# A change to a kernel

A Trainium2 kernel in raw Bass. Each change is traced through the code before it is run; then its result is given, and at the end why.

## The inputs

From the reference program:

~~~python
D_MODEL = 1024
BATCH = 1
SEQ = 256
DEPTH = 1
DEC_BATCH = 8
DEC_SEQ = 16
PAST_LEN = 128
CHUNK = 64
Q_BLOCK = 128
N_MEM = 256
H_R = 4
DK_R = 64
DV_R = 128
ROPE_BASE = 10000.0
H_F = 8
D_F = 64
H_M = 4
D_M = 128
N_BRANCH = 3
N_GROUPS = 4
E_PER_GROUP = 8
D_EXPERT = 256
TOP_K = 2
EPS = 1e-6
RQK_W = H_R * DK_R
RV_W = H_R * DV_R
FOX_W = H_F * D_F
MEM_W = H_M * D_M
GATE_W = N_BRANCH * D_MODEL
SPLIT_SIZES = (RQK_W, RQK_W, RV_W, RV_W, FOX_W, FOX_W, FOX_W, H_F, MEM_W, GATE_W)
SPLIT_POINTS = tuple(sum(SPLIT_SIZES[:i + 1]) for i in range(len(SPLIT_SIZES) - 1))
N_IN = sum(SPLIT_SIZES)
kernel_name = 'hybrid_retention_fox_hmoe_stream_step'
F32 = jnp.float32
~~~

The reference program's inputs, by name, type and shape:

~~~text
x_prompt: float32 [1, 256, 1024]
x_sample: float32 [8, 16, 1024]
state_ret: float32 [1, 8, 4, 64, 128]
cache_fox_k: float32 [1, 8, 128, 8, 64]
cache_fox_v: float32 [1, 8, 128, 8, 64]
cache_fox_logf: float32 [1, 8, 128, 8]
cache_mem_k: float32 [1, 8, 256, 4, 128]
cache_mem_v: float32 [1, 8, 256, 4, 128]
mem_prompt: float32 [1, 256, 1024]
g_norm1: float32 [1, 1024]
w_in: float32 [1, 1024, 6664]
b_forget: float32 [1, 8]
g_fox_q: float32 [1, 64]
g_fox_k: float32 [1, 64]
g_mem_q: float32 [1, 128]
g_mem_in: float32 [1, 1024]
w_mem_kv: float32 [1, 1024, 1024]
g_mem_k: float32 [1, 128]
g_ret_out: float32 [1, 128]
w_br_ret: float32 [1, 512, 1024]
w_br_fox: float32 [1, 512, 1024]
w_br_mem: float32 [1, 512, 1024]
w_out: float32 [1, 1024, 1024]
g_norm2: float32 [1, 1024]
w_route_group: float32 [1, 1024, 4]
b_route_group: float32 [1, 4]
w_route_expert: float32 [1, 1024, 32]
b_route_expert: float32 [1, 32]
w_exp_gate: float32 [1, 4, 8, 1024, 256]
w_exp_up: float32 [1, 4, 8, 1024, 256]
w_exp_down: float32 [1, 4, 8, 256, 1024]
~~~

## The kernel

This version passes the check below. Parts that the changes do not touch are left out, as marked.

~~~python
from contextlib import ExitStack
import numpy as np
import concourse.bass as bass
from concourse import mybir
ALU = mybir.AluOpType
ACT = mybir.ActivationFunctionType
F32 = mybir.dt.float32
F32R = mybir.dt.float32r
AX = mybir.AxisListType.X
P = 128
D = 1024
KT = D // P
T = 3
TOK = T * P
SEQ, NB, NI, PAST, NMEM = 256, 8, 16, 128, 256
HR, HF, HM = 4, 8, 4
NG, NE, DE = 4, 8, 256
EPS = 1e-6
BIG = 1e30
GRAN = 2 * 512
CHUNKS = ([("mem", 8, 2)] * 2 + [("in", 8, 3)] * 7 + [("gate", 8, 3)] * 6 + [("br", 4, 3)] * 6 + [("out", 8, 3)] * 2)
C_MK, C_MV, C_RQK, C_RV, C_RG, C_FQ, C_FK, C_MQ, C_FV = range(9)
C_GATE, C_BR, C_OUT = 9, 15, 21
FIRST = [sum(c[1] // 2 for c in CHUNKS[:i]) for i in range(len(CHUNKS) + 1)]
NGRAN = FIRST[-1]
RAW_SLOTS, PART_SLOTS, PIECES = 4, 3, 18
CONST = {}
_at = 0
for _name, _n in (("ident", P), ("upper", P), ("ones", P), ("ownbatch", P), ("maskwin", 240), ("upper_in_batch", P),
                  ("zeros_causal", 256), ("cos", T * 32), ("sin", T * 32), ("decay_s", HR * P), ("kdec", T * HR),
                  ("inbatch", NB), ("headsum", P), ("onehead", HF), ("rowsel", NB * HF), ("pick", NI), ("rev4", T * 4), ("rev8", T * 8)):
    CONST[_name] = (_at, _n)
    _at += _n
N_CONST = _at
CONST2 = {}
_at = 0
for _name, _n in (("before", P), ("iota1", 512), ("slot", 4), ("token_row", T), ("first_slot", T * 36), ("caps", T * 36)):
    CONST2[_name] = (_at, _n)
    _at += _n
N_CONST2 = _at
CAP = P // 2
NR = NG * NE + NG
PAIRS = NG * NE // 2
QUADS = NG * NE // 4
GAIN = {}
_at = 0
for _name, _n in (("fox_q", 64), ("fox_k", 64), ("mem_q", 128), ("mem_k", 128), ("ret", 128), ("forget", 8), ("route", 36)):
    GAIN[_name] = (_at, _n)
    _at += _n
N_GAIN = _at
def schedule():
    s = []
    ahead = 2
    for g in range(ahead + 1):
        s += [("prep_mem", 2 * g), ("prep_mem", 2 * g + 1), ("split", g)]
    s += [("prep_mem", 6), ("prep_mem", 7)]
    split = ahead + 1
    prep = {1: [("prep_x", k) for k in range(3)], 2: [("prep_x", k) for k in range(3, 6)], 3: [("prep_x", 6), ("prep_x", 7), ("prep_ff",)], 9: [("norm1",)]}
    def granule(g):
        nonlocal split
        while split < min(g + 1 + ahead, NGRAN):
            s.append(("split", split))
            split += 1
        s.append(("k", g))
        s.extend(prep.get(g, []))
    for c in range(C_GATE):
        for g in range(FIRST[c], FIRST[c + 1]):
            granule(g)
            if g == FIRST[C_RQK] + 2:
                s += [("evac", C_MK), ("post", C_MK), ("evac", C_MV), ("post", C_MV)]
            elif g == FIRST[c] and c > C_RQK:
                s += [("evac", c - 1), ("post", c - 1)]
            if g == FIRST[C_FV] + 1:
                s.append(("forget",))
            if g == FIRST[C_FV] + 2:
                s.append(("forget_turn",))
    s.append(("evac", C_GATE - 1))
    s.append(("post", C_GATE - 1))
    pairs = [[("foxp", hp * 2 + hl, t) for hl in range(2)] for t in range(2) for hp in range(4)]
    pairs += [[("memp", h, t) for t in range(2)] for h in range(HM)]
    units = pairs[0] + pairs[1]
    for j, pair in enumerate(pairs[2:]):
        units += [("foxs", j, 0)] * (j < NB) + pair
    early = len(units)
    units += [("mems", bp, 0) for bp in range(NB // 2)]
    gates = iter(range(FIRST[C_GATE], FIRST[C_BR]))
    def gate(evacs=s):
        g = next(gates)
        granule(g)
        if g + 1 in FIRST:
            evacs.append(("evac", chunk_at[g]))
    chunk_at = [c for c in range(len(CHUNKS)) for _ in range(FIRST[c], FIRST[c + 1])]
    for i in range(20):
        s.append(("turn", i))
        if i in (4, 11, 19):
            gate()
    s.append(("decay_sums",))
    gate()
    s += [("ret_s", 0), ("ret_s", 1), ("decay_query",)]
    gate()
    s += [("ret_o", 0), ("ret_s", 2), ("ret_o", 1), ("ret_s", 3)]
    gate()
    s += [("ret_o", 2), ("ret_o", 3)]
    gate()
    s.append(("ret_norm",))
    gate()
    s += [("ret_t", h) for h in range(HR)]
    gate()
    s.append(("ret_state",))
    gate()
    def opened(i):
        s.append(("unit_S", i))
    def turned(i, two):
        s.append(("unit_p", i))
    def values(i, two):
        s.extend(("unit_v", i + x) for x in range(1 + two))
    def pair(i, before, row):
        opened(i)
        if before is not None:
            turned(before, True)
        if row is not None:
            s.append(("unit_o", row))
        s.extend(("unit_s", i + x) for x in range(2))
        s.extend(("unit_w", i + x) for x in range(2))
        gate()
        if before is not None:
            values(before, True)
    pair(0, None, None)
    pair(2, 0, None)
    foxs = [i for i, u in enumerate(units) if u[0] == "foxs"]
    for j, i in enumerate(foxs):
        opened(i)
        turned(i - 2, True)
        if j:
            s.append(("unit_o", i - 3))
        s += [("unit_s", i), ("unit_w", i)]
        if j in (3, 7):
            gate()
        g = next(gates)
        granule(g)
        values(i - 2, True)
        opened(i + 1)
        turned(i, False)
        s.extend(("unit_s", i + 1 + x) for x in range(2))
        s.extend(("unit_w", i + 1 + x) for x in range(2))
        s.append(("k2", g))
        if g + 1 in FIRST:
            s.append(("evac", chunk_at[g]))
        values(i, False)
        if 1 <= j < 5:
            s.append(("parts", j - 1))
    n = early
    assert foxs[-1] == n - 7
    pair(n - 4, n - 6, n - 7)
    pair(n - 2, n - 4, None)
    s += [("parts", 4), ("parts", 5)]
    assert next(gates, None) is None
    def merge(g):
        s.append(("merge", chunk_at[g]))
    r = FIRST[C_BR]
    s += [("mem_caches",), ("unit_p", n - 2), ("parts", 6), ("parts", 7), ("gates", 0)]
    granule(r)
    s += [("unit_v", n - 2), ("unit_v", n - 1), ("gates", 1)]
    granule(r + 1)
    merge(r + 1)
    s += [("gates", 2), ("gates", 3), ("gates", 4), ("gates", 5), ("unit_S", n), ("unit_s", n)]
    granule(r + 2)
    s += [("unit_w", n), ("unit_S", n + 1), ("unit_s", n + 1)]
    granule(r + 3)
    merge(r + 3)
    s += [("unit_p", n), ("unit_w", n + 1), ("unit_S", n + 2), ("unit_s", n + 2), ("unit_v", n)]
    granule(r + 4)
    s += [("unit_o", n), ("unit_p", n + 1), ("unit_w", n + 2), ("unit_S", n + 3), ("unit_s", n + 3), ("unit_v", n + 1)]
    granule(r + 5)
    s += [("unit_w", n + 3)]
    merge(r + 5)
    s += [("unit_o", n + 1), ("unit_p", n + 2), ("unit_v", n + 2), ("unit_p", n + 3), ("unit_o", n + 2), ("unit_v", n + 3), ("unit_o", n + 3)]
    s += [("attention_done",)] + [("parts", j) for j in range(8, 12)]
    c = C_BR + 4
    granule(FIRST[c] - 2)
    granule(FIRST[c] - 1)
    s.append(("merge", c - 1))
    granule(FIRST[c])
    granule(FIRST[c] + 1)
    s.append(("merge", c))
    granule(FIRST[c + 1])
    s.append(("turn_merged", 0))
    granule(FIRST[c + 1] + 1)
    s.append(("merge", c + 1))
    a, b = FIRST[C_OUT], FIRST[C_OUT + 1]
    granule(a)
    granule(a + 1)
    s.append(("turn_merged", 1))
    granule(a + 2)
    granule(a + 3)
    s.append(("residual", 0))
    granule(b)
    s.append(("squares2", 0))
    granule(b + 1)
    s.append(("turn_x2", 0))
    granule(b + 2)
    s += [("x_parts", 0), ("logits", 0)]
    granule(b + 3)
    s += [("residual", 1), ("squares2", 1), ("turn_x2", 1), ("norm2",), ("logits", 1), ("x_parts", 1), ("route",)]
    return s, units
def moe_schedule():
    s = []
    held = {}
    def plain(what, a, j=0):
        s.append((what, a, j, None, None))
    def step(what, a, j, bank):
        s.append((what, a, j, bank, held.get(bank)))
        held[bank] = (what, a, j)
    plain("pick_group", 0)
    plain("best", 0, 0)
    plain("info", 0)
    plain("best", 0, 1)
    step("compact", 0, 0, 0)
    step("compact", 0, 1, 1)
    s.append(("compact_low", 0, 0, 0, None))
    plain("slots", 0)
    plain("info", 1)
    plain("pick_half", 0, 0)
    s.append(("compact_low", 0, 1, 1, None))
    for j in range(2):
        step("gather_half", 0, j, 5 + j)
    plain("pick_half", 0, 1)
    plain("weights", 0)
    for p in range(PAIRS):
        g, pl = divmod(p, 4)
        more = g + 1 < NG
        step("gu", p, 0, 2 + p % 2)
        if p == 0:
            plain("info", 2)
            for j in range(2):
                step("gather_half", 1, j, 5 + j)
            step("rows", 0, 0, 7)
        plain("slot_weight", p)
        if pl == 0:
            plain("pick", 2 * g + 1)
            if more:
                plain("pick_group", g + 1)
        plain("gu_rest", p)
        if p:
            plain("y_out", p - 1)
            plain("back", p - 1)
        if pl == 2 and more:
            plain("split_rows", g + 1)
        plain("silu", p)
        plain("h", p)
        ring = [7, 2 + (p + 1) % 2]
        def ring_step(what, a, j):
            step(what, a, j, ring[0])
            ring.reverse()
        gathers = pl < 2 or more
        if gathers:
            q = 2 * g + 1 + pl // 2
            outs = []
# ... lines 259 to 290 left out
def program(nc, io):
    steps, units = schedule()
    moe = moe_schedule()
    NU = len(units)
    ctx = ExitStack()
    with ctx:
        base = (nc.sbuf_base + 31) // 32 * 32
        def at(name, shape, offset, dt=F32):
            return nc.alloc_sbuf_tensor_at(name, shape, dt, offset=base + offset)
        def sem(name):
            return ctx.enter_context(nc.semaphore(name))
        KB = 1024
# ... lines 303 to 319 left out
        def cst(name):
            a, n = CONST[name]
            return const[:, a:a + n]
        def gn(name):
            a, n = GAIN[name]
            return gain[:, a:a + n]
        used = [0]
        def sm(n):
            a = used[0]
            used[0] += n
            assert used[0] <= 560
            return small[:, a:a + n]
# ... lines 332 to 374 left out
        NF_ROWS = P
# ... lines 376 to 414 left out
        NRT = 1344
# ... lines 416 to 439 left out
        def cst2(name):
            a, n = CONST2[name]
            return const2[:, a:a + n]
        x2_kept = nc.dram_tensor("x2_kept", [P, T, D], F32, kind="Internal").ap()
        ps = ctx.enter_context(nc.psum_tensor("banks", [P, 8, 512], F32))
# ... lines 445 to 452 left out
        u_s, u_max, u_exp, u_p, u_T, u_Te, u_v, u_oe = (sem(n) for n in ("u_s", "u_max", "u_exp", "u_p", "u_T", "u_Te", "u_v", "u_oe"))
# ... lines 454 to 475 left out
            def __init__(self, eng, s):
                self.eng, self.s, self.n = eng, s, 0
            def __call__(self, ins):
                self.n += 1
                ins.then_inc(self.s, 1)
                self.eng.wait_ge(self.s, self.n)
        I32 = mybir.dt.int32
        def piece_of(e, part):
            return 6 * (e // 2) + 2 * part + e % 2
        def second_in(c):
            return (mem_or_second_k if c % 6 // 2 == 1 else mem_or_second_v)[c % 2]
        def wait_second(pe, c):
            pe.wait_ge(second_in(c), 80)
        def wait_piece(pe, c):
            pe.wait_ge(piece_in[c % PIECES], 16 * (c // PIECES + 1 + (c >= PIECES and c % PIECES < 2)))
        def rsqrt(dve, chain, out, x, n):
            tmp = newton[:, 0:n]
            chain(dve.tensor_scalar(tmp.bitcast(I32), x.bitcast(I32), 1, None, ALU.logical_shift_right))
            chain(dve.tensor_scalar(out.bitcast(I32), tmp.bitcast(I32), -1.0, float(0x5F3759DF), ALU.mult, ALU.add))
            for step in range(3):
                chain(dve.tensor_tensor(tmp, out, out, ALU.mult))
                chain(dve.scalar_tensor_tensor(tmp, tmp, -0.5, x, ALU.mult, ALU.mult))
                ins = dve.scalar_tensor_tensor(out, tmp, 1.5, out, ALU.add, ALU.mult)
                if step < 2:
                    chain(ins)
            return ins
        def bank_of(c, t):
            if c < C_GATE:
                return ((0, 1), (2, 3), (4, 5, 6), (7, 0, 1), (2, 3, 4), (5, 6, 7), (0, 1, 2), (3, 4, 5), (0, 1, 2))[c][t]
            if c < C_BR + 4:
                return t
            return 3 * ((c - C_BR + 1) % 2) + t
        def last_user(c, t):
            for b in range(c - 1, -1, -1):
                for u in range(CHUNKS[b][2]):
                    if bank_of(b, u) == bank_of(c, t):
                        return b, u
            return None
        def wait_bank(pe, c, t):
            if last_user(c, t) is None:
                return
            b, u = last_user(c, t)
            if b >= C_BR:
                pe.wait_ge(br_mul, 3 * (b - C_BR) + u + 1)
            elif u == CHUNKS[b][2] - 1:
                pe.wait_ge(acc_evac, b + 1)
            else:
                pe.wait_ge(tile_evac[u], b + 1 if u == 0 else b - 1)
        chunk_of = [c for c in range(len(CHUNKS)) for _ in range(FIRST[c], FIRST[c + 1])]
        Z_OF = {C_FQ: 0, C_FK: 1, C_RV: 2, C_RG: 3, C_RQK: 4, C_FV: 5, C_MQ: 6}
        GATE_SLOT = [0, 1, 6, 4, 2, 3]
        TURN_BANK = [6, 7, 6, 7, 6, 7, 3, 4]
        LOGITS = 5
        RET_O, RET_T = (6, 7, 5, 3), (4, 6, 7, 5)
        MERGED_BANK = (6, 7, 3, 4, 6, 7, 0, 1)
        turns = [(name, j) for name in ("rqk", "fq", "fk", "mq", "mk") for j in range(4)]
        GAMMA_N = [float((1.0 - 2.0 ** (-5.0 - h)) ** NI) for h in range(HR)]
        SINGLE = [u[0] != "foxp" or u[1] % 2 == 1 for u in units]
        ROWED = [u[0] in ("foxs", "mems") for u in units]
        LAST_FOX = max(j for j, u in enumerate(units) if u[0] == "foxs")
        def group_of(i):
            return sum(SINGLE[:i])
        def row_unit(i):
            return sum(ROWED[:i])
        def last_of(i):
            return SINGLE[i]
        NGROUP = group_of(NU - 1) + 1
        rqk, rv, rg, fq, fk, fv, mq = (z[:, Z_OF[c], :, :] for c in (C_RQK, C_RV, C_RG, C_FQ, C_FK, C_FV, C_MQ))
        POSTED = {C_MK: 1, C_RQK: 2, C_RG: 3, C_FQ: 4, C_FK: 5, C_MQ: 6}
        NORMS = {C_MK: (mk[:, :, :], 8, P, "mem_k", 0), C_FQ: (fq, 24, 64, "fox_q", 1), C_FK: (fk, 24, 64, "fox_k", 2), C_MQ: (mq, 12, P, "mem_q", 3)}
        last_norm = [C_MK, C_FQ, C_FK, C_MQ]
        def fox_slot(b):
            return (3, 2, 0, 1)[b % 4]
        def doubled(i):
            return units[i][0] in ("foxp", "memp")
        def keys(i):
            return P if units[i][0] == "foxp" and units[i][2] == 0 else 256
        def turn_wait(eng, j):
            eng.wait_ge(odd_turned if j % 2 else even_turned, j // 2 + 1)
        def turn_out(eng, copy, i):
            name, j = turns[i]
            eng.wait_ge(turn_ready, i + 1)
            dst = {"rqk": rqkT, "fq": fqT, "fk": fkT, "mq": mqT, "mk": mkT}[name]
            n = NMEM if name == "mk" else TOK
            scale = {"fq": 64 ** -0.5, "mq": P ** -0.5}.get(name, 1.0)
            copy(dst[:, j, :], ps[:, 3 + i % 5, 0:n], scale).then_inc(odd_turned if i % 2 else even_turned, 1)
# ... lines 562 to 568 left out
        def R(n):
            a = rt_used[0]
            rt_used[0] += n
            return rt[:, a:a + n]
# ... lines 573 to 588 left out
        def v(a, n):
            return a.rearrange("p (t n) -> p t n", t=T) if n else a
        def wide(a, n):
            return a.unsqueeze(2).to_broadcast([P, T, n])
        def first_best(dve, chain, values, n, mx, tmp, tmp_mx, onehot, rev):
            chain(dve.tensor_reduce(mx, values, AX, ALU.max))
            chain(dve.tensor_tensor(v(tmp, n), values, wide(mx, n), ALU.is_equal))
            chain(dve.tensor_tensor(v(tmp, n), v(tmp, n), v(cst(rev), n), ALU.mult))
            chain(dve.tensor_reduce(tmp_mx, v(tmp, n), AX, ALU.max))
            chain(dve.tensor_tensor(v(onehot, n), v(tmp, n), wide(tmp_mx, n), ALU.is_equal))
        def route_group(dve, chain):
            dve.wait_ge(x2t_lg_ready, KT + 1)
            L = v(r_l, 36)
# ... lines 602 to 634 left out
        def route_slots(dve, chain):
            dve.wait_ge(rank_ready, 2)
            rank = v(ps[:, 6, 0:T * NR], NR)[:, :, 0:32]
            pos = v(r_pos, NR)[:, :, 0:32]
            chain(dve.tensor_tensor(pos, rank, v(cst2("first_slot"), NR)[:, :, 0:32], ALU.add))
            chain(dve.scalar_tensor_tensor(pos, rank, float(CAP), pos, ALU.is_lt, ALU.mult))
            x3 = r_x[:, 0:64 * T].rearrange("p (t r e) -> p t r e", t=T, r=2)
            chain(dve.tensor_tensor(x3, r_member[:, :, 0:2, 0:32], pos.unsqueeze(2).to_broadcast([P, T, 2, 32]), ALU.mult))
            slots = r_slots.rearrange("p (t r) -> p t r", t=T)[:, :, 0:2]
            chain(dve.tensor_reduce(slots, x3, AX, ALU.add))
            dve.tensor_copy(info_parts[:, :, 0:2, 0], slots).then_inc(info_in, 1)
            dve.tensor_scalar(v(r_keep, NR)[:, :, 0:32], rank, float(CAP), None, ALU.is_lt)
# ... lines 647 to 657 left out
            dve.tensor_tensor(info_parts[:, :, 2:4, 1], w, info_parts[:, :, 2:4, 0].bitcast(F32), ALU.subtract).then_inc(info_in, 1)
            chain(dve.tensor_scalar(r_full[0:1, :], r_full[0:1, :], float(CAP), None, ALU.is_gt))
            dve.scalar_tensor_tensor(overflow[0:1, 0:1], r_full_g[0:1, :], float(P), r_full[0:1, :], ALU.is_gt, ALU.max).then_inc(overflow_ready, 1)
        def overflow_weights(dve, chain):
            over = r_over.rearrange("p (t n) -> p t n", t=T)
            lost = r_x[:, 0:T]
            chain(dve.tensor_scalar(over, r_keep.rearrange("p (t n) -> p t n", t=T)[:, :, 0:32], -1.0, 1.0, ALU.mult, ALU.add))
            chain(dve.tensor_scalar(lost, r_slots.rearrange("p (t r) -> p t r", t=T)[:, :, 2], 0.0, None, ALU.is_equal))
            chain(dve.tensor_tensor(over, over, lost.unsqueeze(2).to_broadcast([P, T, NG * NE]), ALU.max))
            for r, r_wr in enumerate((r_w1, r_w2)):
                m_e = r_member[:, :, r, 0:32]
                chain(dve.tensor_tensor(m_e, m_e, over, ALU.mult))
                chain(dve.tensor_tensor(m_e, m_e, r_wr.unsqueeze(2).to_broadcast([P, T, NG * NE]), ALU.mult))
            chain(dve.tensor_tensor(over, r_member[:, :, 0, 0:32], r_member[:, :, 1, 0:32], ALU.add))
        def xs_of(p, k):
            if p < 2:
                return (xs_odd if k // 4 else xs_even), 2 * p + k // 2 % 2 + 1
            return (xs_odd if k // 2 % 2 else xs_even), 2 * (p // 2) + 2 + k // 4 + 1
        def rows_of(g):
            return g + 1
        def group_of_info(i):
            return max(i - 2, 0)
        def rows_fetched(g):
            return (g + 1) // 2 if g % 2 else g // 2
        def if_overflow(eng):
            eng.wait_ge(overflow_ready, 1)
            return eng.If(eng.value_load(overflow[0:1, 0:1], min_val=0, max_val=1))
        @block.sync
        def _(sp):
            def load(dst, src, s):
                sp.dma_start(dst, src).then_inc(s, 16)
            def granule(g):
                old = g - RAW_SLOTS
                if old >= 0:
                    sp.wait_ge(lo_ready, old + 2)
                load(raw[:, g % RAW_SLOTS, :], io["wstream"][g], raw_in[g % RAW_SLOTS])
            def load_piece(c):
                pair, part, e = c // 6, c % 6 // 2, 2 * (c // 6) + c % 2
                if c >= PIECES:
                    old = c - PIECES
                    sp.wait_ge((gu_half, gu_ready, dn_ready)[old % 6 // 2], old // 6 + (1 if old % 6 // 2 else 2))
                load(piece[c % PIECES][:, :], io["wexp"][e, :, 2048 * part:2048 * part + 2048], piece_in[c % PIECES])
            def load_half(c, half):
                part, e, old = c % 6 // 2, 2 * (c // 6) + c % 2, c - PIECES
                sp.wait_ge((gu_half, gu_ready, dn_ready)[old % 6 // 2], old // 6 + (1 if old % 6 // 2 else 2))
                src = io["wexp"][e, :, 2048 * part:2048 * part + 2048]
                dst, s = piece[c % PIECES], second_in(c) if half else piece_in[c % PIECES]
                if part == 1:
                    load(dst[:, 1024 * half:1024 * half + 1024], src[:, 1024 * half:1024 * half + 1024], s)
                else:
                    cols = slice(512 * half, 512 * half + 512)
                    load(dst[:, :].rearrange("p (f d) -> p f d", f=2)[:, :, cols], src.rearrange("p (f d) -> p f d", f=2)[:, :, cols], s)
            load(gk, io["gk"], s_memT[0])
            load(memT[:, 0:2, :], io["memT"][:, 0:2, :], s_memT[0])
            load(raw[:, 0, 0:512], io["wstream"][0, :, 0:512], raw_in[0])
            load(raw[:, 0, 512:1024], io["wstream"][0, :, 512:1024], second_half_in)
            load(memT[:, 2:8, :], io["memT"][:, 2:8, :], s_memT[1])
            for g in range(1, RAW_SLOTS):
                granule(g)
            load(xT[:, :, :], io["xT"], s_xT_ffw)
            load(ffw, io["ffw"], s_xT_ffw)
            for kind, *arg in steps:
                i = arg[0] if arg else 0
                if kind == "k" and i + RAW_SLOTS < NGRAN:
                    granule(i + RAW_SLOTS)
                    early = i - FIRST[C_BR + 3] + 1
                    if early == 5:
                        sp.wait_ge(br_add, 6)
                    if 1 <= early < 6:
                        load_piece(early)
                    elif early == 6:
                        load(x2[:, :, :], io["xtok"], s_x2)
                    if i == 3:
                        load(memtok[:, :, :], io["memtok"], s_memT[1])
                    elif i == 4:
                        load(xtok[:, :, :], io["xtok"], s_xtok_gain)
                        load(gain[:, :], io["gain"], s_xtok_gain)
                    elif i == 9:
                        load(const[:, :], io["const"], s_const_logc)
                        sp.wait_ge(act_lo, 2 * KT + 1)
                        load(logc, io["logc"], s_const_logc)
                elif kind == "post" and i == C_MV:
                    sp.wait_ge(gran_used, FIRST[2])
                    sp.wait_ge(ss_ready, 5)
                    sp.wait_ge(act_lo, 17)
                    load(qtab[:, :, :], io["qtab"], s_ret_in)
                    load(dtab[:, :, :], io["dtab"], s_ret_in)
                elif kind == "forget":
                    sp.wait_ge(ff_ready, 1)
                    load(state[:, :, :, :], io["state"], s_ret_in)
                elif kind == "mem_caches":
                    sp.wait_ge(gran_used, FIRST[C_BR])
                    for b in range(4):
                        load(memk[b][:, :], io["memc"][b, :, 0:1024], memk_in[b // 2])
                    for b in range(2):
                        load(memv[b][:, :], io["memc"][b, :, 1024:2048], memv_in[b // 2])
                elif kind == "unit_v" and units[i][0] == "foxs" and units[i][1] == NB - 1:
                    sp.wait_ge(u_v, i + 1)
                    for b in range(2, 4):
                        load(memv[b][:, :], io["memc"][b, :, 1024:2048], memv_in[b // 2])
                elif kind == "unit_v" and units[i][0] == "mems" and units[i][1] < 2:
                    a = units[i][1]
                    sp.wait_ge(u_v, i + 1)
                    for b in (2 * a + 4, 2 * a + 5):
                        load(memv[b % 4][:, :], io["memc"][b, :, 1024:2048], memv_in[b // 2 % 2])
                elif kind == "unit_s" and units[i][0] == "mems" and units[i][1] < 2:
                    a = units[i][1]
                    sp.wait_ge(u_s, i + 1)
                    for b in (2 * a + 4, 2 * a + 5):
                        load(memk[b % 4][:, :], io["memc"][b, :, 0:1024], memk_in[b // 2 % 2])
                elif kind == "attention_done":
                    sp.wait_ge(u_v, NU)
                    sp.wait_ge(br_add, 3)
                    load_piece(0)
                elif kind == "residual" and i == 0:
                    sp.wait_ge(mt_ready, 8)
                    for c in range(6, 12):
                        load_piece(c)
                    sp.wait_ge(x2_ready, T)
                    sp.dma_start(io["y"][:, :, 0:512], x2[:, :, 0:512]).then_inc(s_x2, 16)
                    sp.dma_start(x2_kept[:, :, 0:512], x2[:, :, 0:512]).then_inc(s_x2, 16)
                elif kind == "residual" and i == 1:
                    sp.wait_ge(x2_ready, 2 * T)
                    sp.dma_start(io["y"][:, :, 512:1024], x2[:, :, 512:1024]).then_inc(s_x2, 16)
                    sp.dma_start(x2_kept[:, :, 512:1024], x2[:, :, 512:1024]).then_inc(s_x2, 16)
                elif kind == "turn_merged" and i == 1:
                    sp.wait_ge(gran_used, FIRST[C_OUT])
                    load(wr[:, :, :], io["wr"], s_route_in)
                    load(const2[:, :], io["const2"], s_route_in)
            sp.wait_ge(gran_used, NGRAN)
            for c in range(12, 6 * PAIRS):
                if c == 15:
                    sp.wait_ge(s_x2, 80)
                    sp.wait_ge(compact_done, 2)
                if c in (PIECES, PIECES + 1):
                    if c == PIECES:
                        for half in range(2):
                            sp.wait_ge(gu_half, half + 1)
                            cols = slice(1024 * half, 1024 * half + 1024)
                            for b in (c, c + 1):
                                part, e = b % 6 // 2, 2 * (b // 6) + b % 2
                                load(piece[b % PIECES][:, cols], io["wexp"][e, :, 2048 * part + 1024 * half:2048 * part + 1024 * half + 1024], piece_in[b % PIECES])
                elif c < 6 * PAIRS - 4:
                    load_piece(c)
                elif c % 2 == 0:
                    for half in range(2):
                        for e2 in range(2):
                            load_half(c + e2, half)
            with if_overflow(sp):
                sp.wait_ge(dn_ready, PAIRS + 1)
                load(x2[:, :, :], x2_kept, s_x2)
                for b in range(2):
                    load(wgu_o[b][:, :], io["wexp"][b], ov_w[b])
                with sp.Fori(0, NG * NE // 2 - 1) as i:
                    for b in range(2):
                        sp.wait_ge(ov_down, 12 * i + 6 * b + 6)
                        load(wgu_o[b][:, :], io["wexp"][bass.ds(2 * i + b + 2, 1)].rearrange("a p c -> p (a c)"), ov_w[b])
                sp.wait_ge(s_y, 16 * NG + 16)
                load(ov_rows[:, :, :], io["y"], s_x2)
                sp.wait_ge(ov_acc, 6 * NG * NE + 1)
                sp.dma_start(io["y"], ov_y[:, :, :]).then_inc(s_x2, 16)
                sp.wait_ge(s_x2, 128)
            with sp.Else():
                pass
            sp.wait_ge(s_y, 16 * NG + 16)
        @block.scalar
        def _(act):
            for kind, *arg in steps:
                i = arg[0] if arg else 0
                if kind == "prep_mem":
                    act.wait_ge(s_memT[min(i // 2, 1)], 16 if i >= 2 else 32)
                    act.activation(memT_hi[:, i, :], memT[:, i, :], ACT.Copy, scale=gk[:, 8 + i:9 + i]).then_inc(act_hi, 1)
                elif kind == "prep_x":
                    act.wait_ge(s_xT_ffw, 32)
                    act.activation(hT_hi[:, i, :], xT[:, i, :], ACT.Copy, scale=gk[:, i:i + 1]).then_inc(act_hi, 1)
                elif kind == "prep_ff":
                    act.wait_ge(s_xT_ffw, 32)
                    act.activation(ffw_hi, ffw.rearrange("p (k n) -> p k n", n=8), ACT.Copy).then_inc(act_hi, 1)
                elif kind == "norm1":
# ... lines 837 to 840 left out
                    for t in range(T):
                        act.wait_ge(ss_ready, 1 + t)
                        act.activation(scratch[:, t % 2, :], xtok[:, t, :], ACT.Square, accum_out=ss[:, t:t + 1]).then_inc(ss_ready, 1)
                elif kind == "split":
                    act.wait_ge(raw_in[i % RAW_SLOTS], 16 * (i // RAW_SLOTS + 1))
                    if i >= PART_SLOTS:
# ... lines 847 to 851 left out
                    else:
                        act.activation(w_hi[:, i % PART_SLOTS, :], raw[:, i % RAW_SLOTS, :], ACT.Copy).then_inc(hi_ready, 1)
                elif kind == "evac":
                    act.wait_ge(rstd_ready, 1)
                    act.wait_ge(gran_used, FIRST[i + 1])
                    if i < C_RQK:
                        dst = (mk, mv)[i][:, :, :]
                    elif i < C_GATE:
                        dst = z[:, Z_OF[i], :, :]
                    else:
                        dst = z[:, GATE_SLOT[i - C_GATE], :, :]
                    if i == C_RQK:
                        act.wait_ge(act_lo, 17)
                    elif i == C_GATE:
                        act.wait_ge(turn_ready, 8)
                    elif i == C_GATE + 1:
                        act.wait_ge(turn_ready, 12)
                        act.wait_ge(s_fk_out, 16)
                    elif i == C_GATE + 2:
                        act.wait_ge(turn_ready, 16)
                    elif i >= C_GATE + 3:
                        act.wait_ge(st_ready, 2)
                        act.wait_ge(kmask_ready, 1)
# ... lines 875 to 915 left out
                elif kind == "unit_s":
# ... lines 917 to 921 left out
                    act.activation(p_sb[:, i % 2, 0:n], src, ACT.Exp, bias=nmax[:, i % 2:i % 2 + 1],
                                   accum_out=rsum[:, i % 2:i % 2 + 1]).then_inc(u_exp, 1)
                elif kind == "unit_p":
                    n, two = keys(i), doubled(i)
                    act.wait_ge(u_T, i + 1 + two)
# ... lines 927 to 929 left out
                    act.activation(pT[:, b0:b1, 0:n], ps[:, 5, :].rearrange("p (u n) -> p u n", u=2)[:, b0:b1, 0:n], ACT.Copy).then_inc(u_Te, 1 + two)
                elif kind == "unit_v" and last_of(i):
                    act.wait_ge(u_v, i + 1)
                    what, a, t = units[i]
# ... lines 934 to 939 left out
                    else:
                        act.activation(o_rows[:, i % 2, 0:n], o, ACT.Copy).then_inc(o_copied, 1)
                elif kind == "unit_o":
                    act.wait_ge(o_turned_back, row_unit(i) + 1)
                    what, a, t = units[i]
# ... lines 945 to 956 left out
                    ins.then_inc(u_oe, 1)
                elif kind == "parts":
                    if i < 4:
                        act.wait_ge(ret_te, HR)
# ... lines 961 to 966 left out
                elif kind == "gates":
                    act.wait_ge(acc_evac, C_BR)
                    act.activation(z[:, GATE_SLOT[i], :, :], z[:, GATE_SLOT[i], :, :], ACT.Sigmoid).then_inc(gate_ready, 1)
                elif kind == "turn_merged":
                    for j in range(4 * i, 4 * i + 4):
                        act.wait_ge(mt_ready, j + 1)
# ... lines 973 to 984 left out
                elif kind == "x_parts":
                    if i == 0:
                        act.activation(neg_ident[:, :], ident, ACT.Copy, scale=-1.0)
                        act.wait_ge(lo_ready, NGRAN)
                    act.wait_ge(x2_ready, T * i + T)
                    for t in range(T):
# ... lines 991 to 995 left out
            for what, a, j, bank, _ in moe:
# ... lines 997 to 1017 left out
                elif what == "gather" and j % 2 == 0:
                    act.wait_ge(gather_done, 4 * a + j + 1)
                    if a >= 2:
                        act.wait_ge(gu_ready, 2 * (a - 1))
                    for k2 in range(2):
                        k = 2 * j + k2
                        ins = act.activation(xs[:, a % 2, k, :], ps[:, bank, 256 * k2:256 * k2 + 256], ACT.Copy, scale=gk[:, 16 + k:17 + k])
                    ins.then_inc(xs_even, 1)
                elif what == "gather_half" and j == 0:
# ... lines 1027 to 1059 left out
        def _(dve):
            chain = Chain(dve, dve_step)
            for kind, *arg in steps:
# ... lines 1063 to 1074 left out
                elif kind == "norm1":
                    dve.wait_ge(ss_ready, 5)
                    chain(dve.tensor_scalar(ss, ss, 1.0 / D, EPS, ALU.mult, ALU.add))
                    rsqrt(dve, chain, rstd, ss, 5).then_inc(rstd_ready, 1)
                elif kind == "split":
                    if i >= PART_SLOTS:
                        dve.wait_ge(gran_used, i - PART_SLOTS + 1)
# ... lines 1082 to 1094 left out
                elif kind == "forget_turn":
# ... lines 1096 to 1099 left out
                    chain(ins)
                    dve.scalar_tensor_tensor(zneg, zf, -1.0, zf, ALU.mult, ALU.min).then_inc(zneg_ready, 1)
                    dve.wait_ge(ln_ready, 2)
                    dve.scalar_tensor_tensor(logf, zf, 0.0, zl, ALU.min, ALU.subtract).then_inc(logf_ready, 1)
                    dve.wait_ge(logf_ready, 1)
                    dve.tensor_copy(pick8.rearrange("p (r h) -> p r h", h=HF), logf[:, 16:24].unsqueeze(1).to_broadcast([P, NI, HF])).then_inc(logf_ready, 1)
# ... lines 1106 to 1177 left out
                elif kind == "merge":
                    c = i - C_BR
                    dve.wait_ge(gran_used, FIRST[i + 1])
                    dve.wait_ge(gate_ready, c + 1)
                    for t in range(T):
                        dve.tensor_tensor(z[:, GATE_SLOT[c], t, :], ps[:, bank_of(i, t), :], z[:, GATE_SLOT[c], t, :], ALU.mult).then_inc(br_mul, 1)
                    if c >= 2:
# ... lines 1185 to 1189 left out
                        for t in range(c >= 4, T):
                            dve.tensor_tensor(z[:, GATE_SLOT[c % 2], t, :], z[:, GATE_SLOT[c % 2], t, :], z[:, GATE_SLOT[c], t, :], ALU.add).then_inc(br_add, 1)
                elif kind == "parts":
                    dve.wait_ge(ot_hi, i + 1)
                    dve.tensor_tensor(oT_lo[:, i, :], oT[:, i, :], oT_hi[:, i, :].bitcast(F32), ALU.subtract).then_inc(ot_lo, 1)
                elif kind == "turn_merged":
                    for j in range(4 * i, 4 * i + 4):
                        dve.wait_ge(mt_hi, j + 1)
# ... lines 1198 to 1225 left out
            for what, a, j, bank, _ in moe:
# ... lines 1227 to 1285 left out
                elif what == "gather_out" and j % 2 == 1:
                    dve.wait_ge(gather_done, 4 * a + j + 1)
                    if a >= 2:
                        dve.wait_ge(gu_ready, 2 * (a - 1))
                    for k2 in range(2):
                        k = 2 * j + k2
                        ins = dve.tensor_scalar(xs[:, a % 2, k, :], ps[:, bank, 256 * k2:256 * k2 + 256], gk[:, 16 + k:17 + k], None, ALU.mult)
                    ins.then_inc(xs_odd, 1)
                elif what == "gu_rest" and a == 1:
# ... lines 1295 to 1345 left out
        def _(pool):
            chain = Chain(pool, pool_step)
            def store(dst, src, s):
                pool.dma_start(dst, src).then_inc(s, 16)
            pool.memset(nf_p[:, :].bitcast(F32), 0.0).then_inc(zeros_and_new, 1)
            for kind, *arg in steps:
# ... lines 1352 to 1423 left out
                elif kind == "unit_s" and i + 1 < NU:
# ... lines 1425 to 1439 left out
                    elif what == "mems":
# ... lines 1441 to 1448 left out
                        ins.then_inc(qb_tables_ready, 1)
                elif kind == "unit_v" and units[i][0] == "foxs" and units[i][1] + 4 < NB:
                    b = units[i][1] + 4
                    pool.wait_ge(u_v, i + 1)
                    store(foxc[fox_slot(b)][:, :], io["foxc"][b], foxc_in[fox_slot(b)])
                elif kind == "merge" and i >= C_BR + 4:
                    c = i - C_BR
                    pool.wait_ge(br_mul, 3 * c + 1)
                    pool.wait_ge(br_add, 3 * (c - 3))
# ... lines 1458 to 1461 left out
                    pool.tensor_copy(before_b[:, :], cst2("before"))
# ... lines 1463 to 1507 left out
        def _(pe):
            mm = nc.tensor.matmul
            def parts(out, xh, xl, wh, wl, start, stop):
                mm(out, xh, wh, start=start, stop=False, skip_group_check=True)
                mm(out, xh, wl, start=False, stop=False, skip_group_check=True)
                return mm(out, xl, wh, start=False, stop=stop, skip_group_check=True)
            def token_ranks(part, c0, n, out):
                kw = dict(skip_group_check=True)
                pe.wait_ge(taken_ready, part + 1)
                pe.wait_ge(qb_tables_ready, NB + NB // 2 + 1)
                for t in range(T):
                    for u in range(t + 1):
                        mm(ps[:, 6, out[t]:out[t] + n], before_b[:, :] if u == t else ones_b[:, :], taken_b[:, NR * u + c0:NR * u + c0 + n], start=u == 0, stop=u == t, **kw)
                for u in range(T):
                    ins = mm(ps[0:1, 7, c0:c0 + n], ones_b[:, 0:1], taken_b[:, NR * u + c0:NR * u + c0 + n], start=u == 0, stop=u == 2, **kw)
                ins.then_inc(rank_ready, 1)
            halved = {a[0] for k, *a in steps if k == "k2"}
            def second_low(t):
                pe.wait_ge(xhi_ready, T + t + 1)
                mm(ps[:, t, :], ident, x2[:, t, 512:1024], start=True, stop=False, skip_group_check=True)
                mm(ps[:, t, :], neg_ident[:, :], x_hi[1][t][:, :], start=False, stop=True, skip_group_check=True).then_inc(xlo_psum, 1)
            for kind, *arg in steps:
                i = arg[0] if arg else 0
                if kind in ("k", "k2"):
                    c = chunk_of[i]
                    what, kt, nt = CHUNKS[c]
                    if i == FIRST[c]:
                        if c == C_BR + 4:
                            pe.wait_ge(u_exp, NU)
                            pe.wait_ge(u_Te, NU)
                    if c in (0, C_RQK):
                        pe.wait_ge(act_lo, (KT if c else 0) + 2 * (i - FIRST[c]) + 2)
                    if what == "br":
                        pe.wait_ge(ot_lo, 4 * ((c - C_BR) // 2) + 2 * (i - FIRST[c]) + 2)
                    if what == "out":
                        pe.wait_ge(mt_evac, max(4 * (c - C_OUT) + 4, 2 * (i - FIRST[c]) + 2))
                    for kk in ((0,) if kind == "k" else (1,)) if i in halved else range(2):
# ... lines 1545 to 1548 left out
                        for t in range(nt):
# ... lines 1550 to 1553 left out
                            xh, xl = {"mem": (memT_hi, memT_lo), "br": (oT_hi, oT_lo), "out": (mT_hi, mT_lo)}.get(what, (hT_hi, hT_lo))
                            j = 4 * ((c - C_BR) // 2) + k if what == "br" else k
                            w = i % PART_SLOTS
                            ins = parts(acc, xh[:, j, tok], xl[:, j, tok], w_hi[:, w, cols], w_lo[:, w, cols], first, last)
                            if what == "out" and last and t < 2:
                                ins.then_inc(out_tile, 1)
                    if kind == "k2" or i not in halved:
                        ins.then_inc(gran_used, 1)
                elif kind == "forget":
# ... lines 1563 to 1576 left out
                elif kind == "turn":
                    name, j = turns[i]
                    if i == 0:
                        pe.wait_ge(s_const_logc, 32)
                        pe.wait_ge(acc_evac, C_GATE - 1)
                        pe.wait_ge(zneg_ready, 1)
                    pe.wait_ge(post_done, POSTED[{"rqk": C_RQK, "fq": C_FQ, "fk": C_FK, "mq": C_MQ, "mk": C_MK}[name]])
# ... lines 1584 to 1661 left out
                elif kind == "unit_S":
# ... lines 1663 to 1699 left out
                    ins.then_inc(u_s, 1)
                elif kind == "unit_p":
                    if i:
                        pe.wait_ge(u_Te, i)
                    for u in range(i, i + 1 + doubled(i)):
# ... lines 1705 to 1708 left out
                        ins.then_inc(u_T, 1)
                elif kind == "unit_v":
                    what, a, t = units[i]
                    nk = keys(i) // P
# ... lines 1713 to 1745 left out
                    ins.then_inc(u_v, 1)
                elif kind == "unit_o":
                    b0 = 6 + group_of(i) % 2
                    pe.wait_ge(o_copied, row_unit(i) + 1)
                    for j in range(2 if units[i][0] == "mems" else 1):
                        ins = nc.tensor.transpose(ps[:, b0, 256 + j * P:256 + (j + 1) * P], o_rows[:, i % 2, j * P:(j + 1) * P], ident)
                    ins.then_inc(o_turned_back, 1)
                elif kind == "turn_merged":
                    for j in range(4 * i, 4 * i + 4):
                        pe.wait_ge(br_add, 9 + 3 * i)
# ... lines 1756 to 1796 left out
            def unread_passes(n):
                for _ in range(n):
                    mm(ps[:, 2, :], pick_g[:, 0, :], x_hi[0][0][:, :], start=True, stop=True, **kw)
# ... lines 1800 to 1813 left out
            for what, a, j, b0, old in moe:
# ... lines 1815 to 1822 left out
                elif what == "info":
                    pe.wait_ge(info_in, min(a, 2) + 1)
                    pe.wait_ge(info_out, a)
                    pe.wait_ge(pick_group, group_of_info(a) + 1)
# ... lines 1827 to 1842 left out
                elif what == "gather_half":
                    pe.wait_ge(pick_ready, a + 1)
                    pe.wait_ge(xg_lo_ready, j + 1)
                    for k2 in range(4):
                        k = 4 * j + k2
                        for x in (xg_hi, xg_lo):
                            ins = mm(ps[:, b0, P * k2:P * k2 + P], x[:, k * P:(k + 1) * P], pick[:, P * a:P * a + P], start=x is xg_hi, stop=x is xg_lo, **kw)
                    ins.then_inc(gather_done, 1)
                elif what == "gather":
                    pe.wait_ge(pick_ready, a + 2)
                    pe.wait_ge(xg_lo_ready, 2 * (a // 2) + j // 2 + 1)
                    for k2 in range(2):
                        k = 2 * j + k2
                        for x in (xg_hi, xg_lo):
                            ins = mm(ps[:, b0, 256 * k2:256 * k2 + 256], x[:, k * P:(k + 1) * P], pick[:, :], start=x is xg_hi, stop=x is xg_lo, **kw)
                    ins.then_inc(gather_done, 1)
                elif what in ("gu", "gu_rest"):
# ... lines 1860 to 1876 left out
                elif what == "hT_out":
                    pe.wait_ge(h_ready, a + 1)
                    if a:
                        pe.wait_ge(hT_evac, a)
                    pe.wait_ge(info_out, min(NG + 2, (a + 3) // 4 + 3))
                    for f in range(2):
                        ins = nc.tensor.transpose(ps[:, 4, f * P:(f + 1) * P], act_h[:, f * P:(f + 1) * P], ident)
# ... lines 1884 to 1944 left out
def constants():
    a = np.zeros((P, N_CONST), np.float64)
    p = np.arange(P)
    def put(name, x):
        o, n = CONST[name]
        a[:, o:o + n] = x.reshape(P, n)
# ... lines 1951 to 1979 left out
    put("rev4", np.tile(4.0 - np.arange(4), (P, T)))
    put("rev8", np.tile(8.0 - np.arange(8), (P, T)))
# ... lines 1982 to 1990 left out
    for name, x in (("before", (p[None, :] > p[:, None]).astype(float)), ("iota1", np.tile(np.arange(512) + 1, (P, 1))),
                    ("slot", P * np.arange(4)[None, :] + p[:, None] + 1), ("token_row", T * p[:, None] + np.arange(T)[None, :] + 1),
                    ("first_slot", np.tile(first, (P, T))), ("caps", np.tile(caps, (P, T)))):
# ... lines 1994 to 1997 left out
OUTS = [("y", (P, T, D)), ("fox_k", (P, T, 512)), ("fox_v", (P, T, 512)), ("logf", (P, T * 8)), ("mem_k", (P, 2, 512)), ("mem_v", (P, 2, 512)),
        ("state_s", (P, 4, HR, P)), ("state_p", (P, 2, P))]
def kernel(**inputs):
# ... lines 2001 to 2006 left out
    def by_token(a, t):
        return c(a.reshape(t, P, -1).transpose(1, 0, 2))
    def turned(a):
        return c(a.reshape(-1, KT, P).transpose(2, 1, 0))
    def granules(w):
        k, n = w.shape
        return w.reshape(k // 256, 2, P, n // 512, 512).transpose(3, 0, 2, 1, 4).reshape(-1, P, GRAN)
    w = g["w_in"][0]
    sizes = [256, 256, 512, 512, 512, 512, 512, 8, 512, 3072]
    cut = np.cumsum([0] + sizes)
    parts = [w[:, cut[i]:cut[i + 1]] for i in range(10)]
    wff = parts[7]
    win = np.concatenate(parts[:6] + [parts[8], parts[6], parts[9]], axis=1)
    stream = [granules(g["w_mem_kv"][0]), granules(win), granules(g["w_br_ret"][0]), granules(g["w_br_fox"][0]), granules(g["w_br_mem"][0]),
              granules(g["w_out"][0])]
# ... lines 2022 to 2031 left out
    arrays = {
        "xT": turned(x), "xtok": by_token(x, T), "memT": turned(mem), "memtok": by_token(mem, 2), "gk": c(gk), "gain": c(np.tile(gain, (P, 1))),
        "const": const, "const2": const2, "dtab": dtab, "qtab": qtab, "ffw": c(wff.reshape(KT, P, 8).transpose(1, 0, 2).reshape(P, 64)),
        "logc": c(np.tile(g["cache_fox_logf"][0].transpose(1, 0, 2).reshape(P, 64), (1, 2))), "wstream": c(np.concatenate(stream)),
# ... lines 2036 to 2041 left out
    io = {k: nc.dram_tensor(f"in_{k}", v.shape, mybir.dt.from_np(v.dtype), kind="ExternalInput").ap() for k, v in arrays.items()}
    io.update({k: nc.dram_tensor(f"out_{k}", s, F32, kind="ExternalOutput").ap() for k, s in OUTS})
# ... lines 2044 to 2046 left out
    def rows(a):
        return a.transpose(1, 0, 2).reshape(a.shape[0] * a.shape[1], -1)
# ... lines 2049 to 2057 left out
~~~

## The check

Each version is built for the chip and then run in the instruction-level simulator with its race detector on. The run must end, and the outputs must be finite and agree with the reference within bounds. A version can fail by a data race, a semaphore race, a deadlock, NaN or inf, wrong values, a read of memory that it has not written, or a refusal by the build. The simulator fills memory that was never written with NaN and refuses most reads of bytes that still belong to an earlier tile. The race detector takes semaphore waits and drains, with what follows from them, as order. Queue order serves between TensorE's matmuls and transposes, except in the row-tile case below; on another engine it does not order a compute instruction's write after an earlier compute instruction's read, whatever the distance. It also counts as data races, when nothing orders them, two engines on one PSUM bank and 32-partition quadrant, reads included; two matmuls from different row tiles of one tiling mode into one bank and quadrant; and two Pool instructions in which different Q7 cores both read or both write the same 16 partitions, the cores being counted from each operand's start partition. A wait on an engine's compute instruction covers its earlier compute instructions. Most reads of SBUF or PSUM bytes last written under another tensor's name are refused, padding included.

## Change 1, to the kernel above

~~~diff
--- before.py
+++ after.py
@@ -56,16 +56,18 @@
     s += [("prep_mem", 6), ("prep_mem", 7)]
     split = ahead + 1
     prep = {1: [("prep_x", k) for k in range(3)], 2: [("prep_x", k) for k in range(3, 6)], 3: [("prep_x", 6), ("prep_x", 7), ("prep_ff",)], 9: [("norm1",)]}
-    def granule(g):
+    def splits(n):
         nonlocal split
-        while split < min(g + 1 + ahead, NGRAN):
+        while split < min(n, NGRAN):
             s.append(("split", split))
             split += 1
+    def granule(g, ahead=ahead):
+        splits(g + 1 + ahead)
         s.append(("k", g))
         s.extend(prep.get(g, []))
     for c in range(C_GATE):
         for g in range(FIRST[c], FIRST[c + 1]):
-            granule(g)
+            granule(g, 1 if g == FIRST[C_GATE] - 1 else ahead)
             if g == FIRST[C_RQK] + 2:
                 s += [("evac", C_MK), ("post", C_MK), ("evac", C_MV), ("post", C_MV)]
             elif g == FIRST[c] and c > C_RQK:
@@ -76,6 +78,7 @@
                 s.append(("forget_turn",))
     s.append(("evac", C_GATE - 1))
     s.append(("post", C_GATE - 1))
+    splits(FIRST[C_GATE] + 2)
     pairs = [[("foxp", hp * 2 + hl, t) for hl in range(2)] for t in range(2) for hp in range(4)]
     pairs += [[("memp", h, t) for t in range(2)] for h in range(HM)]
     units = pairs[0] + pairs[1]
@@ -84,16 +87,16 @@
     early = len(units)
     units += [("mems", bp, 0) for bp in range(NB // 2)]
     gates = iter(range(FIRST[C_GATE], FIRST[C_BR]))
-    def gate(evacs=s):
+    def gate(ahead=ahead):
         g = next(gates)
-        granule(g)
+        granule(g, ahead)
         if g + 1 in FIRST:
-            evacs.append(("evac", chunk_at[g]))
+            s.append(("evac", chunk_at[g]))
     chunk_at = [c for c in range(len(CHUNKS)) for _ in range(FIRST[c], FIRST[c + 1])]
     for i in range(20):
         s.append(("turn", i))
         if i in (4, 11, 19):
-            gate()
+            gate(1)
     s.append(("decay_sums",))
     gate()
     s += [("ret_s", 0), ("ret_s", 1), ("decay_query",)]
@@ -130,11 +133,13 @@
     foxs = [i for i, u in enumerate(units) if u[0] == "foxs"]
     for j, i in enumerate(foxs):
         opened(i)
+        if j == 3:
+            gate()
         turned(i - 2, True)
         if j:
             s.append(("unit_o", i - 3))
         s += [("unit_s", i), ("unit_w", i)]
-        if j in (3, 7):
+        if j == 7:
             gate()
         g = next(gates)
         granule(g)
@@ -161,12 +166,12 @@
     s += [("mem_caches",), ("unit_p", n - 2), ("parts", 6), ("parts", 7), ("gates", 0)]
     granule(r)
     s += [("unit_v", n - 2), ("unit_v", n - 1), ("gates", 1)]
-    granule(r + 1)
+    granule(r + 1, 1)
     merge(r + 1)
     s += [("gates", 2), ("gates", 3), ("gates", 4), ("gates", 5), ("unit_S", n), ("unit_s", n)]
     granule(r + 2)
     s += [("unit_w", n), ("unit_S", n + 1), ("unit_s", n + 1)]
-    granule(r + 3)
+    granule(r + 3, 1)
     merge(r + 3)
     s += [("unit_p", n), ("unit_w", n + 1), ("unit_S", n + 2), ("unit_s", n + 2), ("unit_v", n)]
     granule(r + 4)
@@ -174,11 +179,12 @@
     granule(r + 5)
     s += [("unit_w", n + 3)]
     merge(r + 5)
-    s += [("unit_o", n + 1), ("unit_p", n + 2), ("unit_v", n + 2), ("unit_p", n + 3), ("unit_o", n + 2), ("unit_v", n + 3), ("unit_o", n + 3)]
-    s += [("attention_done",)] + [("parts", j) for j in range(8, 12)]
+    s += [("unit_o", n + 1), ("unit_p", n + 2)]
+    granule(r + 6)
+    s += [("unit_v", n + 2), ("unit_p", n + 3), ("k2", r + 6), ("unit_o", n + 2), ("unit_v", n + 3)]
+    granule(r + 7)
+    s += [("unit_o", n + 3), ("attention_done",), ("k2", r + 7)] + [("parts", j) for j in range(8, 12)]
     c = C_BR + 4
-    granule(FIRST[c] - 2)
-    granule(FIRST[c] - 1)
     s.append(("merge", c - 1))
     granule(FIRST[c])
     granule(FIRST[c] + 1)
@@ -190,7 +196,7 @@
     a, b = FIRST[C_OUT], FIRST[C_OUT + 1]
     granule(a)
     granule(a + 1)
-    s.append(("turn_merged", 1))
+    s += [("turn_merged", 1), ("k2", a + 1)]
     granule(a + 2)
     granule(a + 3)
     s.append(("residual", 0))
@@ -720,10 +726,10 @@
                 i = arg[0] if arg else 0
                 if kind == "k" and i + RAW_SLOTS < NGRAN:
                     granule(i + RAW_SLOTS)
-                    early = i - FIRST[C_BR + 3] + 1
+                    early = i - FIRST[C_BR + 4] + 3
                     if early == 5:
                         sp.wait_ge(br_add, 6)
-                    if 1 <= early < 6:
+                    if 3 <= early < 6:
                         load_piece(early)
                     elif early == 6:
                         load(x2[:, :, :], io["xtok"], s_x2)
@@ -768,7 +774,8 @@
                 elif kind == "attention_done":
                     sp.wait_ge(u_v, NU)
                     sp.wait_ge(br_add, 3)
-                    load_piece(0)
+                    for c in range(3):
+                        load_piece(c)
                 elif kind == "residual" and i == 0:
                     sp.wait_ge(mt_ready, 8)
                     for c in range(6, 12):
~~~

### Trace

1. Hunks in order.
 - a) `splits(n)` is factored out of `granule`, which gains an `ahead` argument. Granule `FIRST[C_GATE] - 1` uses 1. This touches `w_hi`/`w_lo` (3 slots), `raw` (4 slots), `hi_ready`, `lo_ready` and `gran_used`.
 - b) `splits(FIRST[C_GATE] + 2)` comes after the last `post`.
 - c) `gate` takes `ahead`, and `gate(1)` is used among the turns.
 - d) For `j == 3` the extra gate moves to just after `opened(i)`.
 - e) `granule(r + 1, 1)` and `granule(r + 3, 1)`.
 - f) Granules r+6 and r+7 are each split into `k` and `k2` and placed between the last memory units (banks 0 to 2).
 - g) `k2` of a+1 follows `turn_merged 1`.
 - h) SP `early` is rebased, and pieces 1 and 2 move into `attention_done`.

2. Numbers. `FIRST` is 0, 4, 8, then steps of 4 up to FIRST[9]=36 and FIRST[15]=60. It then steps by 2 up to FIRST[21]=72, followed by 76 and 80. So r=60, r+6=66, r+7=67, a=72, FIRST[19]=68. The default `ahead=ahead` is evaluated where `ahead = 2` already exists. No printed caller passes `evacs`, so the signature change breaks nothing.

3. Is every granule split before its matmuls, and are slots free? Granule 34 splits to 36. Granule 35 with ahead 1 asks for n=37 and adds nothing. `splits(38)` then adds split 37, which waits for `gran_used` 37-3+1=35, met by granule 34. Granule 36 with ahead 1 needs n=38 and adds nothing. Granule 37 adds split 38 (needs 36, given by k35), and granule 38 adds split 39 (needs 37). Granule 39 at ahead 2 adds 40 and 41. Split 41 needs 39, given by k38, which is earlier on TensorE. The late split 37 stands after evac 8, which needs only `gran_used` 36, so there is no cycle.

4. Raw reload: SP at `k` i waits `lo_ready` old+2 with old=i, which is split i. Every `k` i still follows split i in the step list, so SP cannot wait for a split that lies behind its own load. Split 41 needs the raw load issued at k37, also earlier.

5. Second region: granule 60 gives splits to 62. Granule 61 with ahead 1 gives none, 62 gives 63 and 64, and 63 with ahead 1 gives none. Granule 64 gives 65 and 66, 65 gives 67, 66 gives 68, and 67 gives 69. Split 64 waits `gran_used` 62 (k61 done). Split 66 waits 64 (k63 done). Split 68 waits 66 (k65). All these precede in the list.

6. Extra gate at j=3. The gates count: 36 to 38 among the turns, 39 to 45 around retention, 46 and 47 in pairs, 48 to 50 for j=0..2, then 51 for the extra one and 52 for the `k`/`k2`. j=4..6 take 53 to 55, j=7 takes 56 and 57, and the pairs take 58 and 59. That is 24, so `assert next(gates, None) is None` holds. Granule 51 closes chunk 12, so `evac 12` now sits before `unit_p i-2`. Does ScalarE block on something behind it? It waits `gran_used` 52. TensorE reaches k51 after `unit_S i`, whose wait lines are left out. That `unit_S` was already ahead of `unit_p i-2`, so any ScalarE result it needs was already issued earlier. Split 53 wants 51, and `k2` 50 lies in j=2.

7. The same evac waits `st_ready` 2 and `kmask_ready` 1 and writes z slot 4, the `rqk` slot. `ret_state` is long past. The writer of `kmask_ready` is in left-out lines. The wait itself protects the data, leaving only a circular wait as a danger. Chunk 12 uses banks 0, 1, 2, and chunk 13's first trip at k52 waits on the evac that now comes earlier. This leaves only a small unseen risk.

8. Granules 66 and 67 in TensorE. Both are in `halved`, so `k` runs kk=0 and `k2` runs kk=1. `gran_used` rises only at `k2`, through `if kind == "k2" or i not in halved`, so it still rises once per granule. Chunk 18 is `br`, and its waits are `ot_lo` 4+0+2=6 and 4+2+2=8. Parts 6 and 7 (counts 7 and 8) stand in the list before granule 60. Only parts 8 to 11 depend on the memory units, and chunk 18 reads j=4..7. The operands are ready.

9. Bank question: does chunk 18 meet a unit's bank? `bank_of(18, t)` gives t, banks 0 to 2. `last_user` is chunk 17, so `wait_bank` asks `br_mul` 7, 8, 9, and `merge(r + 5)` supplies them on VectorE before these steps. Printed unit lines place probability turns in bank 5 and output in `6 + group_of(i) % 2`. Chunk 19, which enters banks 3 to 5, still has the `u_exp` NU and `u_Te` NU waits at k68. The accumulation group left open across `unit_v` and `unit_p` is in other banks. A first matmul clears bits of its own bank only, as the Trainium skill's PSUM page states, so the open sums survive.

10. Unit order after removal of the inserted granules is o n+1, p n+2, v n+2, p n+3, o n+2, v n+3, o n+3, identical to before. Inserted ScalarE work is split 68 before `unit_v n+2`. Its raw load was issued at k64, and SP's waits up to there concern `unit_s n` and `unit_v n`, already past on TensorE. Split 69 sits before k67 and needs `gran_used` 67, given by `k2` 66, which precedes it. Split 70 needs 68, given by `k2` 67, which precedes k68. Neither `k2` is misplaced. `merge` of 18 waits `gran_used` 68, also after `k2` 67.

11. Granule 73 halved: k73 waits `mt_evac` max(4, 4)=4, from `turn_merged 0`. Split 75 at granule 73 needs 73 (k72). Then `turn_merged 1` and `k2` 73 follow. Split 76 at granule 74 needs 74, which `k2` 73 supplies earlier. Chunk 21's banks are 3+t, so 3, 4, 5. If the turns use `MERGED_BANK`, entries 4..7 are 6, 7, 0, 1, disjoint. Banks 0 and 1 held chunk 20 and are covered by `br_add` 12. `out_tile` rises only with `last`, which is k=7 at granule 75 or 79, so halving 73 adds no increment. SP at `turn_merged 1` asks `gran_used` 72, met.

12. SP pieces. The old `early` was i-66+1, and the new one is i-68+3, both i-65. So 3, 4, 5 fall at i=68, 69, 70 and 6 at 71, unchanged. Pieces 1 and 2 used to go out at k66 and k67 after the attention waits plus `lo_ready` 68 and 69. Now SP passes k66 and k67 first, with those same `lo_ready` waits, and then `u_v` NU and `br_add` 3, and only then loads pieces 0, 1, 2. Their set of prior waits is unchanged, so an overlay on memory-unit buffers is protected as well as before. k66 and k67 themselves could run beside piece 1 and 2 loads in the old order too, so nothing they read can newly overlap. `br_add` 3 comes from merge 17, already earlier. Each piece still loads once into its own `piece_in`, so counts hold.

13. Weighing: no printed line gives a race, starvation or double increment. The riskiest new access is chunk 18 accumulating in banks 0 to 2 among the last memory units, closed by `pe.wait_ge(br_mul, 3 * (b - C_BR) + u + 1)`. The left-out split and `kmask_ready` lines leave some doubt, with deadlock the likeliest alternative. The forecast is that the version passes.

Verdict before the run: it passes the check (chance of passing: 88 in 100).

### Result

The version passed the check. It also gave the right result on a Trainium2 chip.

## Why change 1 passed

A near version failed with a data race:

~~~text
RaceCondition: Single-core race (core 0)
WRITE(piece1_111) without proper synchronization with prior op WRITE(memv2_63) that updates mem_or_second_v1 to 48, but this WRITE only waited on mem_or_second_v1 >= 32. Both are SDMA packets (numbered per (queue, engine) ring, over the whole run, in the order their producers registered them): prior is packets on HWDGE queue of SP (qSPDynamicHW) engines 0,1,2,3,4,5,6,7,8,9,10,11,12,13,14,15 (#97 on engine 0); current is packets on HWDGE queue of SP (qSPDynamicHW) engines 0,1,2,3,4,5,6,7,8,9,10,11,12,13,14,15 (#101 on engine 0): same ring (engine 0), but no packet from #97 up to (not including) [cut]
[cut]
~~~

From that version to this one:

~~~diff
--- before.py
+++ after.py
@@ -727,8 +727,8 @@
                 if kind == "k" and i + RAW_SLOTS < NGRAN:
                     granule(i + RAW_SLOTS)
-                    early = i - FIRST[C_BR + 3] + 1
+                    early = i - FIRST[C_BR + 4] + 3
                     if early == 5:
                         sp.wait_ge(br_add, 6)
-                    if 1 <= early < 6:
+                    if 3 <= early < 6:
                         load_piece(early)
                     elif early == 6:
@@ -775,5 +775,6 @@
                     sp.wait_ge(u_v, NU)
                     sp.wait_ge(br_add, 3)
-                    load_piece(0)
+                    for c in range(3):
+                        load_piece(c)
                 elif kind == "residual" and i == 0:
                     sp.wait_ge(mt_ready, 8)
~~~

The edit most easily breaks in SP's expert prefetch. `granule(r + 6)` and `granule(r + 7)` now stand before `attention_done`, so anything SP loads at those `k` steps goes out before `sp.wait_ge(u_v, NU)`.

In the near version `early = i - FIRST[C_BR + 3] + 1` gives 1 at granule 66 and 2 at granule 67, and `if 1 <= early < 6:` loads pieces 1 and 2 there. The printed part of the message names the first of them. `piece1` is written after the `memv2` load that takes `mem_or_second_v1` to 48, which is the b=6 load at `unit_v` of the second memory unit, and only 32 was waited for. So the message shows the two tensors sharing bytes. Both writes are on one SP ring. The Trainium skill's DMA page says that being on one queue does not order them; the completion semaphore does.

This version starts at `if 3 <= early < 6:` (granule 68) and loads pieces 0 to 2 in `for c in range(3):` after `sp.wait_ge(u_v, NU)`. The last `unit_v` likely waits for the caches first, though those lines are left out. Before the change granules 66 and 67 followed `attention_done`, and that order protected the pieces. The near version on a chip: not run.

The trace in hindsight. The forecast was right. Step 12 decided it: pieces 1 and 2 still follow `u_v` NU, so the overlay stays protected. Step 13 ranks the bank 0 to 2 accumulation as riskiest; the near run puts the sharper hazard in step 12.

Step 10 is false in "SP's waits up to there concern unit_s n and unit_v n": `unit_s` n+1 precedes `granule(r + 3)` and has units[i][1] = 1, so SP also waits `u_s` n+2 before k64. That too is met earlier on TensorE, so the conclusion stands.

Steps 6, 7 and 9 rested partly on left-out lines (`unit_S`, the writer of `kmask_ready`, unit banks). The pass settles those doubts about cycles and bank conflicts for the simulator, and the chip run gave the right result.

To carry over. When compute steps move ahead of a phase-end wait, list every load that the DMA-issuing engine hangs on those same steps, and check that each one reusing the phase's buffers still comes after that wait; sharing a queue with the earlier load does not order it.
